# A change to a kernel

A Trainium2 kernel in Tile. Each change is traced through the code before it is run; then its result is given, and at the end why.

## The inputs

From the reference program:

~~~python
D_MODEL = 1024
BATCH = 1
SEQ = 2048
DEPTH = 2
DEC_BATCH = 1
DEC_SEQ = 32
PAST_LEN = 4096
CHUNK = 64
N_A_LAYERS = DEPTH // 2
N_B_LAYERS = DEPTH - N_A_LAYERS
A_HEADS = 8
A_DK = 128
A_DV = 128
A_QK = A_HEADS * A_DK
A_VW = A_HEADS * A_DV
CONV_W = 4
CONV_DIM = 2 * A_QK + A_VW
A_IN = CONV_DIM + A_VW + 2 * A_HEADS
B_Q_HEADS = 16
B_KV_HEADS = 4
B_GROUP = B_Q_HEADS // B_KV_HEADS
B_HD = 64
B_QW = B_Q_HEADS * B_HD
B_KVW = B_KV_HEADS * B_HD
B_IN = 2 * B_QW
WINDOW = 128
WINDOW_CHUNKS = WINDOW // CHUNK
ROPE_DIMS = B_HD // 4
ROPE_THETA = 500000.0
DN_ALPHA = (2 * DEPTH) ** 0.25
DN_BETA = (8 * DEPTH) ** -0.25
LN_EPS = 1e-5
RMS_EPS = 1e-6
kernel_name = 'yoco_gdn_swa_sink_stream_step'
_drawn_inputs = setup_inputs
def setup_inputs(seed: int = 0) -> dict:
    key = jax.random.key(seed)
    ks = jax.random.split(key, 24)
    def nrm(k, shape, scale):
        return jax.random.normal(k, shape, jnp.float32) * scale
    cache_rows = min(WINDOW, PAST_LEN)
    dt = jnp.exp(jax.random.uniform(ks[9], (N_A_LAYERS, A_HEADS), jnp.float32,
                                    minval=math.log(1e-3), maxval=math.log(1e-1)))
    return {
        'x_prompt': nrm(ks[0], (BATCH, SEQ, D_MODEL), 1.0),
        'x_sample': nrm(ks[1], (DEC_BATCH, DEC_SEQ, D_MODEL), 1.0),
        'state_delta': nrm(ks[2], (N_A_LAYERS, DEC_BATCH, A_HEADS, A_DK, A_DV), A_DK ** -0.5),
        'state_conv': nrm(ks[3], (N_A_LAYERS, DEC_BATCH, CONV_W - 1, CONV_DIM), 1.0),
        'cache_k': nrm(ks[4], (DEC_BATCH, cache_rows, B_KV_HEADS, B_HD), 1.0),
        'cache_v': nrm(ks[5], (DEC_BATCH, cache_rows, B_KV_HEADS, B_HD), 1.0),
        'a_w_in': nrm(ks[6], (N_A_LAYERS, D_MODEL, A_IN), D_MODEL ** -0.5),
        'a_conv_w': nrm(ks[7], (N_A_LAYERS, CONV_W, CONV_DIM), CONV_W ** -0.5),
        'a_log': jnp.log(jax.random.uniform(ks[8], (N_A_LAYERS, A_HEADS), jnp.float32, minval=1.0, maxval=16.0)),
        'a_dt_bias': dt + jnp.log(-jnp.expm1(-dt)),
        'a_norm_w': 1.0 + nrm(ks[10], (N_A_LAYERS, A_DV), 0.02),
        'a_w_out': nrm(ks[11], (N_A_LAYERS, A_VW, D_MODEL), (A_VW ** -0.5) * DN_BETA),
        'a_ln_g': 1.0 + nrm(ks[12], (N_A_LAYERS, D_MODEL), 0.02),
        'a_ln_b': nrm(ks[13], (N_A_LAYERS, D_MODEL), 0.02),
        'b_w_kv': nrm(ks[14], (D_MODEL, 2 * B_KVW), D_MODEL ** -0.5),
        'b_w_in': nrm(ks[15], (N_B_LAYERS, D_MODEL, B_IN), D_MODEL ** -0.5),
        'b_sinks': nrm(ks[16], (N_B_LAYERS, B_Q_HEADS), 0.5),
        'b_w_out': nrm(ks[17], (N_B_LAYERS, B_QW, D_MODEL), (B_QW ** -0.5) * DN_BETA),
        'b_ln_g': 1.0 + nrm(ks[18], (N_B_LAYERS, D_MODEL), 0.02),
        'b_ln_b': nrm(ks[19], (N_B_LAYERS, D_MODEL), 0.02),
    }
def setup_inputs(seed=0):
    import zlib
    import numpy as np
    out = dict(_drawn_inputs(seed))
    spreads = {}
    factors = {'a_norm_w': 8.0,
     'a_ln_g': 2.879,
     'a_ln_b': 2.677,
     'b_sinks': 64.0,
     'b_ln_g': 8.416,
     'b_ln_b': 8.252}
    for name, (base, spread) in spreads.items():
        noise = np.random.default_rng([zlib.crc32(name.encode()), seed]).standard_normal(out[name].shape)
        drawn = base * np.exp(spread * noise) if base else spread * noise
        out[name] = __import__('jax').numpy.asarray(drawn.astype(out[name].dtype))
    for name, factor in factors.items():
        out[name] = (out[name] * factor).astype(out[name].dtype)
    return out
~~~

## The kernel

This version passes the check below. Parts that the changes do not touch are left out, as marked.

~~~python
import itertools
import math
from contextlib import ExitStack
import numpy as np
import concourse.bass as bass
import concourse.tile as tile
from concourse import mybir
F32 = mybir.dt.float32
F32R = mybir.dt.float32r
I32 = mybir.dt.int32
AF = mybir.ActivationFunctionType
ALU = mybir.AluOpType
# ... lines 13 to 16 left out
NP = 2048
NS = 32
NT = NP + NS
# ... lines 20 to 24 left out
LN_EPS = 1e-5
# ... lines 26 to 28 left out
def new_pool(tc, es, name, bufs=1, space=None, side=None):
    kw = {"reuse_waits": "tile"}
    if side is not None:
        kw["side"] = side
    if space is not None:
        kw["space"] = space
    return es.enter_context(tc.tile_pool(name=name, bufs=bufs, **kw))
# ... lines 36 to 62 left out
UNITS = [("v", 0), ("k", 0)] + [(c, j) for j in range(4) for c in "qz"]
SLOTS = ("P1", "P2", "P3", "P4", "P5", "P6", "P7", "P8")
SOURCES = {"v": "w_v", "k": "w_k", "q": "b_w_q", "z": "b_w_z"}
def presplit(nc, pool, I, T):
    V = nc.vector
# ... lines 68 to 70 left out
        V.tensor_tensor(out=hl[:, 1], in0=src, in1=hl[:, 0], op=ALU.subtract)
# ... lines 72 to 122 left out
def drain(gen):
    for _ in gen:
        pass
class P1:
    def __init__(self, tc, left, right, mid, I, O, T, G):
        self.nc, self.I, self.O, self.T, self.G = tc.nc, I, O, T, G
# ... lines 129 to 134 left out
        self.one = one = new_pool(tc, mid, "p1_one", 1, side="right")
        self.ppr = new_pool(tc, right, "p1_psr", 4, PSUM, side="right")
        self.pt = new_pool(tc, mid, "p1_pt", 2, PSUM, side="right")
        self.turn = 0
# ... lines 139 to 171 left out
        nc, I, T, G, big, one = self.nc, self.I, self.T, self.G, self.big, self.one
# ... lines 173 to 258 left out
    def block(self, R, w, b):
        ps = self.ps()
        drain(project(self.nc, ps[:, :TB], w, self.x[b]))
# ... lines 262 to 304 left out
    V = nc.vector
# ... lines 306 to 313 left out
    V.tensor_tensor(out=x, in0=abT[:, :, 0:8], in1=bcast(dtb), op=ALU.add)
    V.scalar_tensor_tensor(out=e, in0=x, scalar=-1.0, in1=x, op0=ALU.mult, op1=ALU.min)
    nc.scalar.activation(e, e, AF.Exp)
    V.tensor_scalar(out=s, in0=e, scalar1=2.0, scalar2=None, op0=ALU.add)
    V.reciprocal(out=s, in_=s)
    V.tensor_tensor(out=s, in0=s, in1=e, op=ALU.mult)
    V.tensor_tensor(out=w, in0=s, in1=s, op=ALU.mult)
    V.tensor_scalar(out=r, in0=w, scalar1=1.0 / 15.0, scalar2=None, op0=ALU.mult)
    for c in (13, 11, 9, 7, 5, 3):
        V.scalar_tensor_tensor(out=r, in0=r, scalar=1.0 / c, in1=w, op0=ALU.add, op1=ALU.mult)
    V.tensor_scalar(out=r, in0=r, scalar1=1.0, scalar2=2.0, op0=ALU.add, op1=ALU.mult)
    V.tensor_tensor(out=r, in0=r, in1=s, op=ALU.mult)
    V.scalar_tensor_tensor(out=r, in0=x, scalar=0.0, in1=r, op0=ALU.max, op1=ALU.add)
    V.scalar_tensor_tensor(out=r, in0=r, scalar=-1.0, in1=bcast(al), op0=ALU.mult, op1=ALU.mult)
    nc.gpsimd.memset(G["ekd"][:, NTT - 1, :], 0.0)
    nc.scalar.activation(w, abT[:, :, 8:16], AF.Exp, scale=-1.0)
    V.tensor_scalar(out=w, in0=w, scalar1=1.0, scalar2=None, op0=ALU.add)
    V.reciprocal(out=G["cc"], in_=w)
# ... lines 332 to 345 left out
    V.tensor_tensor(out=gl, in0=gl, in1=gc, op=ALU.subtract)
    nc.scalar.activation(G["ekd"][:, 0:NTT - 1, :], gl[:, 0:NTT - 1, :], AF.Exp)
    nc.scalar.activation(G["ekd"][:32, NTT - 1, :], gl[:32, NTT - 1, :], AF.Exp)
    V.tensor_scalar(out=G["ngc"][:], in0=gc, scalar1=-1.0, scalar2=None, op0=ALU.mult)
# ... lines 350 to 357 left out
    V = nc.vector
# ... lines 359 to 361 left out
    V.tensor_scalar(out=ei, in0=xi, scalar1=23, scalar2=None, op0=ALU.logical_shift_right)
    V.tensor_scalar(out=mi, in0=xi, scalar1=0x7FFFFF, scalar2=0x3F800000, op0=ALU.bitwise_and, op1=ALU.bitwise_or)
    V.tensor_copy(s[:], ei)
    V.tensor_scalar(out=e[:], in0=s[:], scalar1=-127.0, scalar2=math.log(2.0), op0=ALU.add, op1=ALU.mult)
    V.tensor_tensor(out=out, in0=out, in1=e[:], op=ALU.add)
    V.tensor_scalar(out=s[:], in0=m[:], scalar1=1.0, scalar2=None, op0=ALU.add)
    V.reciprocal(out=s[:], in_=s[:])
    V.scalar_tensor_tensor(out=s[:], in0=m[:], scalar=-1.0, in1=s[:], op0=ALU.add, op1=ALU.mult)
    V.tensor_tensor(out=m[:], in0=s[:], in1=s[:], op=ALU.mult)
    V.tensor_scalar(out=r[:], in0=m[:], scalar1=1.0 / 15.0, scalar2=None, op0=ALU.mult)
    for c in (13, 11, 9, 7, 5, 3):
        V.scalar_tensor_tensor(out=r[:], in0=r[:], scalar=1.0 / c, in1=m[:], op0=ALU.add, op1=ALU.mult)
    V.tensor_scalar(out=r[:], in0=r[:], scalar1=1.0, scalar2=2.0, op0=ALU.add, op1=ALU.mult)
    V.tensor_tensor(out=r[:], in0=r[:], in1=s[:], op=ALU.mult)
    V.tensor_tensor(out=out, in0=out, in1=r[:], op=ALU.add)
def norms(nc, G, parts, sel, kind, one, pt):
    V = nc.vector
# ... lines 379 to 385 left out
    V.tensor_scalar(out=x[:].rearrange("p (t h) -> p t h", h=H), in0=pv.rearrange("p h t -> p t h"),
                    scalar1=4e-6, scalar2=None, op0=ALU.add)
    xv = x[:].rearrange("p (t h) -> p t h", h=H)
    if kind == 0:
        V.tensor_scalar(out=G["eq"][:], in0=xv, scalar1=128.0 * RMS_EPS, scalar2=None, op0=ALU.mult)
        return
    rv = rsqrt_power(nc, G, one, x[:], 128, w, "n")[:].rearrange("p (t h) -> p t h", h=H)
    V.scalar_tensor_tensor(out=G["hn"][:], in0=xv, scalar=0.5, in1=rv, op0=ALU.mult, op1=ALU.mult)
    V.reciprocal(out=x[:], in_=x[:])
    V.tensor_tensor(out=G["cc"], in0=G["cc"], in1=xv, op=ALU.mult)
    V.tensor_tensor(out=G["ekd"][:], in0=G["ekd"][:], in1=G["cc"], op=ALU.mult)
    add_log(nc, G["ngc"][:].rearrange("p t h -> p (t h)"), G["cc"].rearrange("p t h -> p (t h)"), one, 128, w)
def rsqrt_power(nc, G, pool, x, n, w, tag, small=0.0):
# ... lines 399 to 405 left out
    def __init__(self, t0, n):
        self.t0, self.n, self.ti, self.ready = t0, n, t0 // 128, False
class Delta:
    SPLIT = 25
    def __init__(self, tc, es, I, O, T, G):
        self.nc, self.I, self.O, self.T, self.G = tc.nc, I, O, T, G
        nc = tc.nc
        R = "right"
        self.one = one = new_pool(tc, es, "d_one", 1, side=R)
        self.two = new_pool(tc, es, "d_two", 2, side=R)
        self.four = new_pool(tc, es, "d_four", 4, side=R)
        self.sml = new_pool(tc, es, "d_sml", 1, side=R)
        self.keep = self.two
        self.pa = new_pool(tc, es, "d_pa", 2, PSUM, side=R)
        self.pb = new_pool(tc, es, "d_pb", 1, PSUM, side=R)
        self.pc = new_pool(tc, es, "d_pc", 2, PSUM, side=R)
        self.pd = new_pool(tc, es, "d_pd", 1, PSUM, side=R)
        self.constants()
        self.ta = one.tile([128, 8, 64], F32, tag="tf", name="ta")
        nc.gpsimd.memset(self.ta[0:32, :, 32:64], 0.0)
        self.ub = one.tile([64, 4, 64], F32, tag="ub", name="ub")
        nc.gpsimd.memset(self.ub[32:64, :, 0:32], 0.0)
        self.yb = one.tile([64, 4, 64], F32, tag="yb", name="yb")
        self.u = one.tile([128, 8, 128], F32, tag="u", name="u")
        nc.gpsimd.memset(self.u[:], 0.0)
        self.y1 = one.tile([128, 8, 32], F32, tag="y1", name="y1")
        self.S = [one.tile([128, 4, 128], F32, tag=f"Sp{q}", name="Sp") for q in range(2)]
        for S in self.S:
            nc.gpsimd.memset(S[:], 0.0)
    def constants(self):
        nc, one = self.nc, self.one
# ... lines 437 to 443 left out
    def load(self, ch, name, halves=(0, 1)):
        nc, T, n = self.nc, self.T, ch.n
        ts = slice(ch.t0, ch.t0 + n)
        pool, tag, bufs = (self.sml, "vz", 5) if name in "vz" else (self.four, name, 5 if name == "q" else 4)
        tiles = ch.__dict__.setdefault(name, [])
        for q in halves:
            hs = slice(q * 4, q * 4 + 4)
# ... lines 451 to 453 left out
            else:
                src = T[name][hs, :, ts].rearrange("h p t -> p h t") if name == "z" else T[name][ch.ti, :, hs, :n]
# ... lines 456 to 458 left out
        nc, V, G = self.nc, self.nc.vector, self.G
# ... lines 460 to 472 left out
    def lower(self, ch):
        nc, V = self.nc, self.nc.vector
# ... lines 475 to 477 left out
        for q in range(2):
            hs = slice(q * 4, q * 4 + 4)
# ... lines 480 to 508 left out
        nc, G, n = self.nc, self.G, ch.n
# ... lines 510 to 521 left out
        nc, G, n = self.nc, self.G, ch.n
# ... lines 523 to 533 left out
        nc, V, n = self.nc, self.nc.vector, ch.n
# ... lines 535 to 556 left out
        nc, V = self.nc, self.nc.vector
# ... lines 558 to 564 left out
    def invert(self, ch):
        nc, V = self.nc, self.nc.vector
# ... lines 567 to 569 left out
        pairs = [(slice(r, r + 32), slice(r + 32, r + 64)) for r in (0, 64)]
# ... lines 571 to 614 left out
        nc, V, n = self.nc, self.nc.vector, ch.n
# ... lines 616 to 621 left out
    def changes(self, ch):
        nc, n = self.nc, ch.n
        ch.vs = []
        for q in range(2):
            vp = self.pc.tile([128, 4, 128], F32, tag="sc", name="vp")
# ... lines 627 to 649 left out
    def advance(self, ch):
        nc, V, G, n = self.nc, self.nc.vector, self.G, ch.n
# ... lines 652 to 657 left out
        for q in range(2):
            for j in range(4):
                h = q * 4 + j
                S = self.S[q][:, j, :]
# ... lines 662 to 686 left out
        nc, V, T, n = self.nc, self.nc.vector, self.T, ch.n
# ... lines 688 to 695 left out
    def run(self, chunks, S, first, second, side, done):
        V, P = self.nc.vector, self.nc.gpsimd
# ... lines 698 to 710 left out
        drain(self.decays(c0))
# ... lines 712 to 720 left out
        drain(self.powers(c0))
        drain(self.fade(c0))
# ... lines 723 to 729 left out
        drain(self.powers(c1))
        drain(self.decays(c2))
# ... lines 732 to 738 left out
        for i in range(len(chunks) + 1):
# ... lines 740 to 745 left out
            vp, a, sq, t = (gen(f, c) for f, c in ((self.changes, ch), (self.advance, ch), (self.squares, ch),
# ... lines 747 to 752 left out
            if n2:
                drain(self.chain(n2, P, 0, self.SPLIT))
# ... lines 755 to 769 left out
            if n2:
                drain(self.powers(n2))
# ... lines 772 to 776 left out
            if not ch:
                self.load(c0, "z")
                drain(self.emit(c0))
# ... lines 780 to 788 left out
            drain(t)
# ... lines 790 to 808 left out
            drain(r)
# ... lines 810 to 828 left out
    def sampled(self, pool):
        S = []
# ... lines 831 to 835 left out
class Ahead(Delta):
    def __init__(self, tc, es, left, I, O, T, G):
        self.nc, self.I, self.O, self.T, self.G = tc.nc, I, O, T, G
        self.keep = new_pool(tc, left, "a_keep", 2, side="left")
        self.one = new_pool(tc, es, "a_one", 1, side="right")
        self.two = self.sml = self.one
        self.four = new_pool(tc, es, "a_four", 2, side="right")
        self.pa = new_pool(tc, es, "a_pa", 2, PSUM, side="right")
        self.constants()
    def inverses(self, chunks):
# ... lines 846 to 851 left out
        for i, (ch, tmp) in enumerate(zip(chunks, tmps)):
            drain(self.decays(tmp))
# ... lines 854 to 857 left out
            drain(low)
# ... lines 859 to 861 left out
            for _ in range(16):
                drain(itertools.islice(chain, 4))
# ... lines 864 to 878 left out
class OutNorm:
    def __init__(self, tc, es, name, side, I, pre, banks, wo, G):
        self.nc = nc = tc.nc
        self.G = G
        self.one = new_pool(tc, es, name + "_one", 1, side=side)
        self.two = new_pool(tc, es, name + "_two", 2, side=side)
        self.pp = new_pool(tc, es, name + "_pp", banks, PSUM, side=side)
        self.tabs = None
        self.tables = lambda: ln_tables(nc, self.one, I[pre + "_ln_g"], I[pre + "_ln_b"])
        self.rest = load_out_weights(nc, self.one, wo, nc.scalar)
        self.w = next(self.rest)
# ... lines 890 to 904 left out
    def tile(self, got, n, tail=False):
        nc, V = self.nc, self.nc.vector
# ... lines 907 to 921 left out
        V.bn_aggr(out=mv[:n], in_=st[:n])
        rs = rsqrt_power(nc, self.G, self.two, mv[:n, 1:2], n, 1, "ln", LN_EPS)
# ... lines 924 to 938 left out
class O1:
    def __init__(self, tc, es, I, O, T, G):
        self.nc, self.I, self.T, self.G = tc.nc, I, T, G
        self.on = OutNorm(tc, es, "o1", "left", I, "a", 2, T["wo"][0], G)
        self.steps = 0
        self.bank = None
    def fetch(self, c0, row, n):
        return self.on.fetch(self.T["g"][c0 // 128, :, :, :n], self.I["x"][row:row + n, :], n)
    def turned(self, h, c0, row, n):
        nc, T = self.nc, self.T
        room = None if self.bank is not None else self.on.one.tile([128, KC, 128], F32, tag="g", name="hT")
        for q in range(2):
# ... lines 951 to 955 left out
            hT = room[:, q * 4:q * 4 + 4] if self.bank is None else self.room()[:]
# ... lines 957 to 959 left out
    def tiles(self, tiles, ready, more):
        late = extra = iter(())
        got = self.fetch(*tiles[0])
        yield 0.0
        got = self.on.split(got, tiles[0][2])
        yield 0.0
        for i, t in enumerate(tiles):
            if i == 8:
                extra = more(0)
            while not all(ready(u) for u in tiles[i + 1:i + 2]):
                yield 1.0
            ahead = self.fetch(*tiles[i + 1]) if i + 1 < len(tiles) else None
            for j, out in enumerate(self.on.tile(got, t[2], True)):
                if isinstance(out, float):
                    yield out
                    next(extra, None)
                    if j == 3 and ahead is not None:
                        ahead = self.on.split(ahead, tiles[i + 1][2])
                    if j >= 6:
                        yield from itertools.islice(late, 1)
            self.nc.sync.dma_start(self.T["h"][t[1]:t[1] + t[2], :], out[:t[2]])
            late = self.turned(out, *t)
            got = ahead
# ... lines 983 to 985 left out
        yield from late
class P2:
    SCALES = {"v": 1.0, "k": 1.0, "q": 0.125, "z": 0.5}
    RING = 12
    PLAIN = (("P1", "P2"), ("P8", "P4"))
    ORDER = ("P1", "P6", "P5", "P7", "P2", "P3", "P4")
# ... lines 992 to 997 stand in the diff
        self.ppr = new_pool(tc, right, "p2_psr", 2, PSUM, side="right")
        self.ppl = None
        self.fine = False
        self.turn = 0
        self.todo, self.second, self.staged = [], [], []
    def load_right(self):
# ... lines 1004 to 1006 left out
        def fetch(k):
            raw = self.wk.tile([128, TB], F32, tag=("ra", "rs")[k % 2], name="act_raw", bufs=4 - k % 2)
            nc.sync.dma_start(raw[:], self.T["hT"][k, :, 0:TB])
            raws.append(raw)
# ... lines 1011 to 1016 left out
            nc.gpsimd.tensor_tensor(out=self.x0[1][k][:], in0=raws[k][:], in1=self.x0[0][k][:], op=ALU.subtract)
            if k + 3 < KC:
                fetch(k + 3)
# ... lines 1020 to 1025 stand in the diff
    def high(self, name, k, src):
        h, l = (self.resl.tile([128, TB], F32R, tag=f"{name}{s}{k}", name="xs_" + s) for s in "hl")
        self.nc.scalar.copy(h[:], src[:])
        self.x[name][k] = h, l
    def low(self, name, k, src, sub):
        h, l = self.x[name][k]
        sub.tensor_tensor(out=l[:], in0=src[:], in1=h[:], op=ALU.subtract)
    def fetch(self, ph, k):
        t0 = (2 * ph - 1) * TB
        raw = {}
        for h, b in ((0, 0), (0, 1), (1, 1), (1, 0)):
            raw[h, b] = t = self.stg.tile([128, TB], F32, tag=f"s{h}{b}", name=f"b{h + 1}{b + 1}")
            self.nc.sync.dma_start(t[:], self.T["hT"][4 * h + k, :, t0 + b * TB:t0 + b * TB + TB])
        self.staged.append(raw)
    def load_pair(self, ph):
        nc, V = self.nc, self.nc.vector
# ... lines 1042 to 1050 left out
        def first(k):
            b11, b12, b21, b22 = quads(k)
            self.high("P1", k, b11)
            sum(b12, b22, b12, ALU.subtract)
            self.high("P3", k, b22)
            self.low("P3", k, b22, V)
            self.low("P1", k, b11, V)
            self.high("P2", k, b21)
            self.low("P2", k, b21, V)
# ... lines 1060 to 1076 left out
        first(0)
        yield
        for k in range(4):
            second(k)
            yield
            if k < 3:
                first(k + 1)
# ... lines 1084 to 1089 left out
    def load(self, most=2):
        for _ in range(most):
            if self.loads and len(self.held) < self.RING:
                what, slot = self.loads.pop(0)
                w = self.wp.tile([128, 2, 4, 128], F32R, tag="w", name="w")
                if what is None:
                    flat = w[:].rearrange("p s k c -> p (s k c)")
                    self.nc.scalar.dma_start(flat.bitcast(F32), self.T["wo"][1][slot // 2, :, slot % 2])
                    self.out.append(flat)
                else:
                    src = self.T["w2"][UNITS.index(what[:2]), SLOTS.index(slot)]
                    self.nc.scalar.dma_start(w[:].rearrange("p s k c -> p s (k c)").bitcast(F32), src)
                self.held.append((what, slot, w))
    def weight(self, what, slot):
        whose, which, w = self.held.pop(0)
        assert (whose, which) == (what, slot)
        return w
# ... lines 1107 to 1113 stand in the diff
            xh, xl = x[k]
            nc.tensor.matmul(ps, w[:, 0, k], xh[:], start=first and k == 0, stop=False, skip_group_check=True)
            nc.tensor.matmul(ps, w[:, 0, k], xl[:], start=False, stop=False, skip_group_check=True)
            nc.tensor.matmul(ps, w[:, 1, k], xh[:], start=False, stop=last and k == 3, skip_group_check=True)
    def units(self, units):
        self.loads = [(u, s) for u in units for s in self.slots(u)] + [(None, i) for i in range(self.RING)]
# ... lines 1120 to 1124 left out
    def after(self):
# ... lines 1126 to 1128 left out
        for _ in range(2):
            if self.todo:
                then = self.todo.pop(0)()
                if then is not None:
                    self.second.append(then)
# ... lines 1134 to 1136 left out
    def plain(self, unit):
        kind, j, _ = unit
# ... lines 1139 to 1156 left out
    def winograd(self, unit):
        kind, j, ph = unit
        nc, V, x = self.nc, self.nc.vector, self.x
# ... lines 1160 to 1162 left out
        def new(tag):
            pool, bufs = (self.wk, 4) if tag == "ra" else (self.resl, 1)
# ... lines 1165 to 1209 left out
    def post(self, kind, i, a, t0, cs, off):
        nc, V, O, T = self.nc, self.nc.vector, self.O, self.T
        ts = slice(t0, t0 + TB)
        def gate():
            s = self.wk.tile([128, TB], F32, tag="rs", name="zs")
# ... lines 1215 to 1217 left out
        def turn():
            tr = self.right_ps()[:].rearrange("p (t c) -> p t c", t=4)
            va = self.wk.tile([128, TB], F32, tag="rs", name="va")
            vb = self.wk.tile([128, TB], F32, tag="rs", name="vb")
            vt = va[:, 0:384].rearrange("p (t c) -> p t c", t=3)
            for t in range(4):
                m = min(128, TB - t * 128)
                nc.tensor.transpose(tr[:m, t, :], a[:, t * 128:t * 128 + m], self.G["ident"][:, :])
            nc.scalar.copy(vt, tr[:, 0:3, :])
            nc.scalar.copy(vb[:TB - 384, 0:128], tr[:TB - 384, 3, :])
            cs = slice(i * 128, i * 128 + 128)
            nc.sync.dma_start(T["bv"][t0:t0 + 384, cs].rearrange("(t p) c -> p t c", p=128), vt)
            nc.sync.dma_start(T["bv"][t0 + 384:t0 + TB, cs], vb[:TB - 384, 0:128])
        def rope():
            s = self.wk.tile([128, TB], F32, tag="rs", name="rs")
            V.stream_shuffle(s[:], a[:], [(i + 8) % 16 if i < 16 else i for i in range(32)])
            cos, sin = (c[:, off:off + TB] for c in cs)
# ... lines 1235 to 1237 left out
        def add(s):
            V.tensor_tensor(out=a[:], in0=a[:], in1=s[:], op=ALU.add)
            nc.sync.dma_start(T["bk" if kind == "k" else "bq"][i, :, ts], a[:])
            if kind == "k" and t0 + TB == NT:
                nc.scalar.dma_start(O["k_last"][i, :, :], a[:, TB - 160:TB])
# ... lines 1243 to 1249 stand in the diff
        self.one = one = new_pool(tc, left, "t_one", 1, side=L)
        self.two = new_pool(tc, left, "t_two", 2, side=L)
        self.thr = new_pool(tc, left, "t_thr", 3, side=L)
        self.ps_s = new_pool(tc, left, "t_ps", 2, PSUM, side=L)
        self.ps_t = [new_pool(tc, left, "t_pt", 1, PSUM, side=L)]
        self.ps_o = new_pool(tc, left, "t_po", 1, PSUM, side=L)
        self.turns = 0
# ... lines 1257 to 1276 stand in the diff
        self.otwo = new_pool(tc, right, "u_two", 2, side=R)
        self.oone = new_pool(tc, right, "u_one", 1, side=R)
        self.pp = new_pool(tc, right, "u_pp", 1, PSUM, side=R)
        self.ps_t.append(new_pool(tc, right, "u_pt", 1, PSUM, side=R))
# ... lines 1281 to 1287 left out
    def load_k(self, a, z):
        src = self.T["bk"][:, :, a * 64:z * 64].rearrange("a p t -> p a t")
        self.nc.sync.dma_start(self.kT[:, :, a * 64:z * 64], src)
    def load_v(self, a, z):
# ... lines 1292 to 1303 stand in the diff
        self.turns += 1
        return self.ps_t[self.turns % len(self.ps_t)].tile([128, 3, 128], F32, tag="tr", name="tr")
    def start(self, n):
        nc, T, two = self.nc, self.T, self.two
        key = n if n == "s" else n // 2
        if key in self.data:
# ... lines 1310 to 1317 stand in the diff
            nc.sync.dma_start(self.ks[:, :, 0:128], self.I["cache_kT"].rearrange("a p t -> p a t"))
            nc.sync.dma_start(self.ks[:, :, 128:160], T["bk"][:, :, NP:NT].rearrange("a p t -> p a t"))
            self.vc = one.tile([128, 256], F32, tag="vc", name="vc")
            nc.sync.dma_start(self.vc[:], self.I["cache_v"])
# ... lines 1322 to 1331 stand in the diff
        return self.data[key]
    @staticmethod
    def keys(n):
        c0 = max(0, n - 2)
        nk = (n - c0 + 1) * 64
        pair = None if n == 0 else (n // 2 - 1 + n % 2)
        one = None if n == 1 else n if n % 2 == 0 else n - 2
        at = 0 if pair is None else (pair * 2 - c0) * 64
        return c0 * 64, nk, pair, at, one, 0 if one is None else (one - c0) * 64
    def scores(self, n):
        nc, V, thr = self.nc, self.nc.vector, self.thr
        qs = self.start(n)[0]
        tiles = []
        for p in range(2):
            S = self.scores_tile()
            if n == "s":
                for half in range(2):
                    hs = slice(half * 64, half * 64 + 64)
                    nc.tensor.matmul(S[:, half, 0, :160], qs[hs, p * 4:p * 4 + 4, :], self.ks[hs, p, :],
                                     start=True, stop=True)
# ... lines 1352 to 1362 stand in the diff
            nm, es_ = (thr.tile([128, 4], F32, tag=t, name=t, bufs=4) for t in ("nm", "es"))
            V.tensor_reduce(out=nm[:, :c], in_=S, axis=AX.X, op=ALU.max, negate=True)
            V.tensor_tensor(out=nm[:, :c], in0=nm[:, :c], in1=sink, op=ALU.min)
            V.tensor_tensor(out=es_[:, :c], in0=nm[:, :c], in1=sink, op=ALU.subtract)
            self.probs[n, p] = S, nm, es_
    def exps(self, n, p):
        nc, thr = self.nc, self.thr
        S, nm, es_ = self.probs[n, p]
        c, nk = S.shape[1:]
        P = thr.tile([128, 4, 192], F32, tag="P", name="P")
        sm = thr.tile([128, 4], F32, tag="sm", name="sm", bufs=4)
        for u in range(c):
            nc.scalar.activation(P[:, u, :nk], S[:, u, :], AF.Exp, bias=nm[:, u:u + 1], scale=1.0,
                                 accum_out=sm[:, u:u + 1])
        nc.scalar.activation(es_[:, :c], es_[:, :c], AF.Exp)
        self.probs[n, p] = P, sm, es_, c, nk
    def norm(self, n, p):
        nc, V, thr = self.nc, self.nc.vector, self.thr
        P, sm, es_, c, nk = self.probs[n, p]
        V.tensor_tensor(out=sm[:, :c], in0=sm[:, :c], in1=es_[:, :c], op=ALU.add)
        V.reciprocal(out=sm[:, :c], in_=sm[:, :c])
        def scale(out, part, f):
            nc.gpsimd.tensor_tensor(out=out, in0=part, in1=f, op=ALU.mult)
        one = None
        if n == "s":
            scale(P[:, :2, :nk], P[:, :2, :nk], sm[:, :2].unsqueeze(2).to_broadcast([128, 2, nk]))
        else:
            _, _, pair, at, single, off = self.keys(n)
            if pair is not None:
# ... lines 1392 to 1398 stand in the diff
        self.probs[n, p] = P, one
    def turn(self, n, p):
        nc, V, thr, ident = self.nc, self.nc.vector, self.thr, self.G["ident"]
        P, single = self.probs.pop((n, p))
        pt = thr.tile([128, 6, 128], F32, tag="pt", name="pt")
        self.turned[n, p] = pt
        if n == "s":
            for half in range(2):
                tr = self.turn_tile()
                nc.tensor.transpose(tr[:, 0, :], P[:, half, 0:128], ident[:, :])
                nc.tensor.transpose(tr[:32, 1, :], P[:, half, 128:160], ident[:, :])
                nc.scalar.copy(pt[:, 2 * half, :], tr[:, 0, :])
                V.tensor_copy(pt[:32, 2 * half + 1, :], tr[:32, 1, :])
                yield
            return
        _, _, pair, at, one, _ = self.keys(n)
        src = []
        if pair is not None:
            src += [(c, P[:, c, at:at + 128]) for c in range(4)]
        if one is not None:
            src += [(4 + u, single[:, u].rearrange("r h k -> r (h k)")) for u in range(2)]
        for copy in (nc.scalar.copy, V.tensor_copy):
            now, src = src[:3], src[3:]
            if now:
                tr = self.turn_tile()
                for i, (_, a) in enumerate(now):
                    nc.tensor.transpose(tr[:, i, :], a, ident[:, :])
                c = now[0][0]
                copy(pt[:, c:c + len(now), :], tr[:, :len(now), :])
            yield
    def values(self, n):
# ... lines 1430 to 1435 stand in the diff
                for half in range(2):
                    gs = slice((p * 2 + half) * 64, (p * 2 + half) * 64 + 64)
                    oo = ot[half * 64:half * 64 + 64, p, 0:128]
                    nc.tensor.matmul(oo, self.vc[:, gs], pt[:, 2 * half, :], start=True, stop=False)
                    nc.tensor.matmul(oo, self.vn[:, gs], pt[:32, 2 * half + 1, :], start=False, stop=True)
                of = ot[:, p, 0:128].rearrange("p (t k) -> p t k", t=4)
                sl = slice(0, NS)
            else:
                _, _, pair, _, one, _ = self.keys(n)
                if pair is not None:
                    for h in range(2):
                        hs = slice(h * 64, h * 64 + 64)
                        nc.tensor.matmul(ot[hs, p], self.vp[:, pair, p * 128 + h * 64:p * 128 + h * 64 + 64],
                                         pt[:, 2 * h:2 * h + 2, :], start=True, stop=one is None)
                if one is not None:
                    for h in range(2):
                        hs = slice(h * 64, h * 64 + 64)
                        nc.tensor.matmul(ot[hs, p], self.vd[:, one, p, hs], pt[:, 4:6, :],
# ... lines 1454 to 1473 stand in the diff
                yield
            else:
                for i, step in enumerate(itertools.chain(self.turn(self.prev, 0), self.turn(self.prev, 1))):
                    if i == 1:
                        self.exps(n, 1)
# ... lines 1479 to 1486 stand in the diff
            self.scores(n)
            self.exps(n, 0)
        next(self.out)
        drain(self.turn(m, 0))
        if n is not None:
            self.exps(n, 1)
            self.norm(n, 0)
        next(self.out)
        drain(self.turn(m, 1))
        if n is not None:
            self.norm(n, 1)
        next(self.out)
        next(self.out)
        self.values(m)
    def rest(self):
        self.beside(None)
        self.late = True
        drain(self.out)
        for f in self.todo:
            f()
    def ready(self):
        nc, pool = self.nc, self.otwo
        t0, n, graw = self.pend.pop(0)
        r = pool.tile([128, D], F32, tag="r", name="r")
        nc.sync.dma_start(r[:n], self.T["h"][t0:t0 + n, :])
        ghi = pool.tile([128, KC, 128], F32R, tag="g_hi", name="g_hi")
        glo = pool.tile([128, KC, 128], F32R, tag="g_lo", name="g_lo")
# ... lines 1514 to 1521 stand in the diff
            for j in self.finish(*got, last):
                if j == 2:
                    for f in self.todo:
                        f()
                    self.todo = []
                if j >= 4 and ahead is None and self.pend:
                    ahead = self.ready()
                yield
            got = ahead
    def finish(self, t0, n, r, ghi, glo, tail):
        nc, V, pool = self.nc, self.nc.vector, self.otwo
        st = pool.tile([128, 2, 6], F32, tag="st", name="st")
        w, tabs = self.w, self.tabs
        both = self.scores_tile() if self.late else None
        for c in range(2):
            cs = slice(c * 512, c * 512 + 512)
# ... lines 1538 to 1552 left out
        V.bn_aggr(out=mv[:n], in_=st[:n])
        rs = rsqrt_power(nc, self.G, pool, mv[:n, 1:2], n, 1, "ln", LN_EPS)
# ... lines 1555 to 1573 left out
class Filler:
    def __init__(self, gen):
        self.gen, self.owed, self.done = gen, 0.0, False
# ... lines 1577 to 1587 left out
def program(tc, I, O, T, G):
    nc = tc.nc
    left, right, mid = ExitStack(), ExitStack(), ExitStack()
# ... lines 1591 to 1594 left out
    chunks = [Chunk(NP, NS)] + [Chunk(t * 128, 128) for t in range(16)]
    zs = p1.z((0, 1, 2), zp, ("zth", "z"), p1.ps, p1.gate)
    ahead = Ahead(tc, mid, left, I, O, T, G).inverses(chunks[:2])
    ET = mybir.EngineType
    with tc.manual_schedule(engines={ET.PE, ET.DVE, ET.Activation}):
        for n in ahead:
            drain(itertools.islice(zs, n))
        drain(zs)
# ... lines 1603 to 1605 left out
    right.close()
    delta = Delta(tc, right, I, O, T, G)
    S = delta.sampled(zp)
    sent = set()
    o1 = []
    def gated():
        yield from p1.z((3, 4), zp, ("zth", "z"), p1.left_ps, kept)
        left.close()
        o1.append(O1(tc, left, I, O, T, G))
    def side():
        if o1:
            next(o1[0].on.rest, None)
# ... lines 1618 to 1620 left out
    def both(a, b):
        for _ in a:
            drain(itertools.islice(b, 2))
        drain(b)
    def outputs():
        tiles = [(t * 128, t * 128, min(128, NT - t * 128)) for t in range(NTT)]
        yield from o1[0].tiles(tiles, lambda t: t[0] in sent, more)
    def more(i):
        if i == 0:
            yield from p2[0].load_right()
            fill.append(p2[0].units(sequence))
            next(fill[0])
        else:
            if i == 1:
                for k in range(3):
# ... lines 1636 to 1642 stand in the diff
    first, second = Filler(gated()), Filler(outputs())
    def done(ch):
        sent.add(ch.t0)
    with tc.manual_schedule(engines={ET.PE, ET.DVE, ET.Activation}):
        delta.run(chunks, S, first, second, side, done)
    right.close()
    ring = ExitStack()
    p2.append(P2(tc, ring, right, mid, I, O, T, G))
    o1[0].room = p2[0].spare
    o1[0].bank = p2[0].right_ps
    with tc.manual_schedule(engines={ET.PE, ET.DVE, ET.Activation}):
        second.rest()
    left.close()
    p2 = p2[0]
    p2.open_left(left)
    late = fill[0]
    with tc.manual_schedule(engines={ET.PE, ET.DVE, ET.Activation, ET.Pool}):
        both(itertools.islice(late, 10), p2.load_pair(1))
        drain(itertools.islice(late, 49))
        for k in range(3):
# ... lines 1663 to 1689 stand in the diff
            att.beside(n)
        att.rest()
    left.close()
    right.close()
    ring.close()
def make_consts(tc, I, pool):
    nc = tc.nc
    G = {}
# ... lines 1698 to 1702 left out
        G[name] = pool.tile([128, NTT, H], F32, tag=name, name="t_" + name)
    return G
OUT_SHAPES = {
# ... lines 1706 to 1712 left out
    "y": (NT, D),
# ... lines 1714 to 1782 left out
def kernel(**inputs):
# ... lines 1784 to 1787 left out
    arrays, I, O = {}, {}, {}
# ... lines 1789 to 1791 left out
    for k, shape in OUT_SHAPES.items():
        O[k] = nc.dram_tensor(f"out_{k}", shape, F32, kind="ExternalOutput").ap()
# ... lines 1794 to 1809 left out
    outs = (
# ... lines 1811 to 1822 left out
~~~

## The check

Each version is built for the chip and then run in the instruction-level simulator with its race detector on. The run must end, and the outputs must be finite and agree with the reference within bounds. A version can fail by a data race, a semaphore race, a deadlock, NaN or inf, wrong values, a read of memory that it has not written, or a refusal by the build. The simulator fills memory that was never written with NaN and refuses most reads of bytes that still belong to an earlier tile. Tile gives a tile its slot at its first write; tiles of one tag take their slots in the order in which the code first writes them, while other ready work may be reordered; a deadlock over slots is found when the kernel is built.

## Change 1, to the kernel above

~~~diff
--- before.py
+++ after.py
@@ -992,6 +992,18 @@
     def __init__(self, tc, ring, right, mid, I, O, T, G):
         self.tc, self.nc, self.I, self.O, self.T, self.G = tc, tc.nc, I, O, T, G
         self.wp = new_pool(tc, ring, "p2_w", self.RING, side="right")
+        self.kp = new_pool(tc, ring, "p2_keep", 1, side="right")
+        nsk = self.kp.tile([128, 8], F32, tag="nsk", name="nsk")
+        sks = self.kp.tile([128, 4], F32, tag="sks", name="sks")
+        for i in range(2):
+            self.nc.sync.dma_start(nsk[i * 64:i * 64 + 64, :], I["sinks"][i].partition_broadcast(64))
+        for i in range(4):
+            self.nc.sync.dma_start(sks[i * 32:i * 32 + 32, :], I["sinks_s"][i].partition_broadcast(32))
+        for t in (nsk, sks):
+            self.nc.gpsimd.tensor_scalar(out=t[:], in0=t[:], scalar1=-1.0, scalar2=None, op0=ALU.mult)
+        kTa = self.kp.tile([128, 2, 256], F32, tag="kTa", name="kTa")
+        self.keep = self.queries, kTa, nsk, sks
+        self.ahead = {}
         self.res = new_pool(tc, right, "p2_res", 1, side="right")
         self.wk = new_pool(tc, right, "p2_wk", 3, side="right")
         self.stg = new_pool(tc, mid, "p2_stg", 3, side="right")
@@ -1020,6 +1032,24 @@
         self.cs0 = [self.res.tile([128, TB], F32, tag=c, name=c + "0") for c in ("cos", "sin")]
         for t, c in zip(self.cs0, ("cos", "sin")):
             nc.sync.dma_start(t[:], self.I[c][:, 0:TB])
+    def queries(self, n):
+        if n not in self.ahead:
+            nc, T = self.nc, self.T
+            if n == "s":
+                qs = self.kp.tile([128, 8, NS], F32, tag="qs", name="qs", bufs=2)
+                nc.sync.dma_start(qs[:], T["bq"][:, :, NP:NT].rearrange("h p t -> p h t"))
+            else:
+                qs = self.kp.tile([128, 2, 8, 64], F32, tag="qs", name="qs", bufs=2)
+                for i in range(2):
+                    tk = (n + i) * 64
+                    nc.sync.dma_start(qs[:, i], T["bq"][:, :, tk:tk + 64].rearrange("h p t -> p h t"))
+            self.ahead[n] = qs
+        return self.ahead[n]
+    def first_keys(self):
+        src = self.T["bk"][:, :, 512:768].rearrange("a p t -> p a t")
+        self.nc.sync.dma_start(self.keep[1][:], src)
+        self.queries(10)
+        self.queries(12)
     def open_left(self, left):
         self.resl = new_pool(self.tc, left, "p2_resl", 1, side="left")
         self.ppl = new_pool(self.tc, left, "p2_psl", 6, PSUM, side="left")
@@ -1107,7 +1137,7 @@
     def right_ps(self):
         return self.ppr.tile([128, 512], F32, tag="ps", name="ps")
     def spare(self):
-        return self.wk.tile([128, 4, 128], F32, tag="hT", name="hT", bufs=2)
+        return self.wk.tile([128, 4, 128], F32, tag="rs", name="hT")
     def product(self, ps, w, x, first, last, ks=range(4)):
         nc = self.nc
         for k in ks:
@@ -1243,7 +1273,8 @@
                 nc.scalar.dma_start(O["s_kT"][i, :, 96:128], a[:, TB - NS:TB])
         self.todo.append({"z": gate, "v": lambda: turn}.get(kind, rope))
 class Attention:
-    def __init__(self, tc, left, I, O, T, G):
+    def __init__(self, tc, left, keep, I, O, T, G):
+        self.keep = keep
         self.tc, self.nc, self.I, self.O, self.T, self.G = tc, tc.nc, I, O, T, G
         nc, V = tc.nc, tc.nc.vector
         L = "left"
@@ -1257,20 +1288,10 @@
         self.kT = one.tile([128, 2, NP], F32, tag="kT", name="kT")
         self.vd = one.tile([128, 32, 2, 128], F32, tag="vd", name="vd")
         self.vp = one.tile([128, 16, 256], F32, tag="vp", name="vp")
+        self.qs, self.kTa, self.nsk, self.sks = keep
         self.pend, self.todo, self.prev = [], [], None
         self.data, self.probs, self.turned = {}, {}, {}
         self.late = False
-        self.out = self.outs()
-    def sinks(self):
-        nc, V, I, one = self.nc, self.nc.vector, self.I, self.one
-        self.nsk = one.tile([128, 8], F32, tag="nsk", name="nsk")
-        self.sks = one.tile([128, 4], F32, tag="sks", name="sks")
-        for i in range(2):
-            nc.sync.dma_start(self.nsk[i * 64:i * 64 + 64, :], I["sinks"][i].partition_broadcast(64))
-        for i in range(4):
-            nc.sync.dma_start(self.sks[i * 32:i * 32 + 32, :], I["sinks_s"][i].partition_broadcast(32))
-        V.tensor_scalar(out=self.nsk[:], in0=self.nsk[:], scalar1=-1.0, scalar2=None, op0=ALU.mult)
-        V.tensor_scalar(out=self.sks[:], in0=self.sks[:], scalar1=-1.0, scalar2=None, op0=ALU.mult)
     def open_right(self, right, pieces):
         nc, tc = self.nc, self.tc
         R = "right"
@@ -1292,12 +1313,12 @@
         nc, T = self.nc, self.T
         both = T["bv"][a * 64:z * 64, :].rearrange("(c k) d -> k c d", k=128)
         nc.sync.dma_start(self.vp[:, a // 2:z // 2, :], both)
-        src = T["bv"][0:NP, :].rearrange("(c k) (p d) -> k c p d", k=64, p=2)
-        for i in range(2):
-            rows, off = slice(i * 64, i * 64 + 64), slice(64 - i * 64, 128 - i * 64)
+        for h in range(2):
+            rows, off = slice(h * 64, h * 64 + 64), slice(64 - h * 64, 128 - h * 64)
             nc.gpsimd.memset(self.vd[rows, a:z, :, off], 0.0)
-            for p in range(2):
-                nc.sync.dma_start(self.vd[rows, a:z, p, rows], src[:, a:z, p, rows])
+            for odd in range(2):
+                src = self.vp[odd * 64:odd * 64 + 64, a // 2:z // 2, :].rearrange("k b (p h d) -> k b p h d", p=2, h=2)
+                nc.gpsimd.tensor_copy(self.vd[rows, a + odd:z:2, :, rows], src[:, :, :, h])
     def scores_tile(self):
         return self.ps_s.tile([128, 2, 2, 256], F32, tag="S", name="S")
     def turn_tile(self):
@@ -1310,8 +1331,7 @@
             return self.data[key]
         zs = two.tile([128, 8, 128], F32, tag="zs", name="zs")
         if n == "s":
-            qs = two.tile([128, 8, NS], F32, tag="qs", name="qs")
-            nc.sync.dma_start(qs[:], T["bq"][:, :, NP:NT].rearrange("h p t -> p h t"))
+            qs = self.qs(n)
             nc.sync.dma_start(zs[:, :, :NS], T["bz"][:, :, NP:NT].rearrange("h p t -> p h t"))
             one = self.one
             self.ks = one.tile([128, 2, 160], F32, tag="ks", name="ks")
@@ -1322,10 +1342,7 @@
             self.vn = one.tile([32, 256], F32, tag="vn", name="vn")
             nc.sync.dma_start(self.vn[:], T["bv"][NP:NT, :])
         else:
-            qs = two.tile([128, 2, 8, 64], F32, tag="qs", name="qs")
-            for i in range(2):
-                tk = (n + i) * 64
-                nc.sync.dma_start(qs[:, i], T["bq"][:, :, tk:tk + 64].rearrange("h p t -> p h t"))
+            qs = self.qs(n)
             nc.sync.dma_start(zs[:], T["bz"][:, :, n * 64:n * 64 + 128].rearrange("h p t -> p h t"))
         graw = self.thr.tile([128, 8, 128], F32, tag="graw", name="graw", bufs=4)
         self.data[key] = qs, zs, graw
@@ -1352,11 +1369,14 @@
                 tiles.append((S[:, :, 0, :160], self.sks[:, p * 2:p * 2 + 2]))
             else:
                 k0, nk = self.keys(n)[:2]
+                kT = self.kT
+                if 10 <= n < 12:
+                    kT, k0 = self.kTa, k0 - 512
                 for u in range(2):
                     for half in range(2):
                         hs = slice(half * 64, half * 64 + 64)
                         nc.tensor.matmul(S[:, half, u, :nk], qs[hs, n % 2, p * 4 + 2 * u:p * 4 + 2 * u + 2, :],
-                                         self.kT[hs, p, k0:k0 + nk], start=True, stop=True)
+                                         kT[hs, p, k0:k0 + nk], start=True, stop=True)
                 tiles.append((S[:, :, :, :nk].rearrange("r h u k -> r (h u) k"), self.nsk[:, p * 4:p * 4 + 4]))
         for p, (S, sink) in enumerate(tiles):
             c = S.shape[1]
@@ -1392,7 +1412,7 @@
                 part = P[:, :, at:at + 128]
                 scale(part, part, sm[:].unsqueeze(2).to_broadcast([128, 4, 128]))
             if single is not None:
-                one = thr.tile([128, 2, 2, 64], F32, tag="P1", name="P1", bufs=4)
+                one = thr.tile([128, 2, 2, 64], F32, tag="P1", name="P1")
                 f = sm[:].rearrange("r (h u) -> r h u", u=2).unsqueeze(3).to_broadcast([128, 2, 2, 64])
                 scale(one[:].rearrange("r u h k -> r h u k"),
                       P[:, :, off:off + 64].rearrange("r (h u) k -> r h u k", h=2), f)
@@ -1430,6 +1450,7 @@
         nc, V = self.nc, self.nc.vector
         _, zs, graw = self.start(n)
         ot = self.ps_o.tile([128, 2, 256], F32, tag="ot", name="ot")
+        gated = []
         for p in range(2):
             pt = self.turned.pop((n, p))
             if n == "s":
@@ -1454,20 +1475,22 @@
                                          start=pair is None, stop=True)
                 of = ot[:, p].rearrange("q (t k) -> q t k", t=4)
                 sl = slice((n % 2) * 64, (n % 2) * 64 + 64)
+            gated.append((p, of))
+        for p, of in gated:
             V.tensor_tensor(out=graw[:, p * 4:p * 4 + 4, sl], in0=of, in1=zs[:, p * 4:p * 4 + 4, sl], op=ALU.mult)
         if n == "s":
             self.pend.append((NP, NS, graw))
         elif n % 2 == 1:
             self.pend.append(((n - 1) * 64, 128, graw))
-    def opening(self, chunks, wait):
-        for _ in range(wait):
-            yield
+    def opening(self, chunks):
+        yield
+        yield
         for n in chunks:
             self.scores(n)
             self.exps(n, 0)
             if self.prev is None:
                 self.exps(n, 1)
-                for _ in range(4):
+                for _ in range(5):
                     yield
                 self.norm(n, 0)
                 self.norm(n, 1)
@@ -1479,8 +1502,24 @@
                     yield
                     if i >= 2:
                         self.norm(n, i - 2)
+                yield
                 self.values(self.prev)
             self.prev = n
+        yield
+    def first(self, n):
+        m, self.prev = self.prev, n
+        got = self.ready()
+        self.out = self.outs(got)
+        self.scores(n)
+        self.exps(n, 0)
+        drain(self.turn(m, 0))
+        self.exps(n, 1)
+        self.norm(n, 0)
+        drain(self.turn(m, 1))
+        self.norm(n, 1)
+        for _ in range(4):
+            next(self.out)
+        self.values(m)
     def beside(self, n):
         m, self.prev = self.prev, n
         if n is not None:
@@ -1514,8 +1553,7 @@
         nc.scalar.copy(ghi[:, :, :n], graw[:, :, :n])
         nc.gpsimd.tensor_tensor(out=glo[:, :, :n], in0=graw[:, :, :n], in1=ghi[:, :, :n], op=ALU.subtract)
         return t0, n, r, ghi, glo
-    def outs(self):
-        got = self.ready()
+    def outs(self, got):
         while got is not None:
             ahead = None
             last = self.late and not self.pend
@@ -1636,7 +1674,7 @@
                     p2[0].fetch(1, k)
             yield from itertools.islice(fill[0], 2 * i)
     p2, fill = [], []
-    pairs = [("v", 0), ("z", 0), ("k", 0), ("z", 1), ("q", 0), ("z", 2), ("q", 1), ("z", 3), ("q", 2), ("q", 3)]
+    pairs = [("v", 0), ("z", 0), ("k", 0), ("q", 0), ("z", 1), ("q", 1), ("z", 2), ("q", 2), ("q", 3), ("z", 3)]
     sequence = [("z", j, 0) for j in range(4)] + [p + (1,) for p in pairs]
     sequence += [("v", 0, 0), ("k", 0, 0), ("q", 0, 0)] + [p + (2,) for p in pairs]
     sequence += [("q", j, 0) for j in range(1, 4)]
@@ -1663,27 +1701,31 @@
             p2.fetch(2, k)
         drain(itertools.islice(late, 21))
         both(itertools.islice(late, 12), p2.load_pair(2))
-        drain(itertools.islice(late, 70))
+        drain(itertools.islice(late, 35))
+        p2.first_keys()
+        drain(itertools.islice(late, 35))
         p2.rest()
     p2.ppl = None
     left.close()
     mid.close()
-    att = Attention(tc, left, I, O, T, G)
+    att = Attention(tc, left, p2.keep, I, O, T, G)
     order = list(range(10, 32)) + ["s"] + list(range(10))
     p2.fine = True
     with tc.manual_schedule(engines={ET.PE, ET.DVE, ET.Activation}):
-        att.load_k(8, 14)
-        att.start(10)
-        att.sinks()
-        for a, z in ((14, 18), (18, 24), (24, 32)):
-            att.load_v(a - (6 if a == 14 else 0), z)
-            att.load_k(a, z)
-        for _ in att.opening([order.pop(0) for _ in range(4)], 6):
+        att.load_k(10, 14)
+        att.load_v(8, 14)
+        loads = iter(((14, 18), (18, 24), (24, 32)))
+        for i, _ in enumerate(att.opening([order.pop(0) for _ in range(4)])):
             drain(itertools.islice(late, 1))
+            if i in (8, 13, 18):
+                a, z = next(loads)
+                att.load_k(a, z)
+                att.load_v(a, z)
         drain(late)
         p2.rest()
         right.close()
         att.open_right(right, p2.out)
+        att.first(order.pop(0))
         att.load_k(0, 8)
         att.load_v(0, 8)
         for n in order:
~~~

### Trace

1. The diff, hunk by hunk.
 - `P2.__init__`: new ring pool `p2_keep` with `nsk`, `sks`, `kTa` [128,2,256]; sinks loaded by DMA and negated on GpSimd.
 - `queries`, `first_keys`: `qs` moves into `p2_keep` with bufs=2; `kTa` takes `bk` tokens 512:768.
 - `spare`: the `hT` tile moves to tag `rs`.
 - `Attention.__init__`: takes `keep`; `sinks()` goes.
 - `load_v`: `vd` is filled by GpSimd copies from `vp` instead of DMAs.
 - `start`: `qs` comes from `self.qs(n)`.
 - `scores`: chunks 10 and 11 use `kTa`.
 - `norm`: `P1` goes from 4 bufs to the pool's 3.
 - `values`: both gate multiplies follow both sets of matmuls in `ot`.
 - `opening`, `first`, `outs(got)`: changed yields and a new first step.
 - `program`: pair order, `first_keys` between two 35-step drains, `load_k(10, 14)`, `load_v(8, 14)`, later loads at i = 8, 13, 18.

2. Are the sinks written before use? Both halves of `nsk` (0:64, 64:128) and all four quarters of `sks` are loaded, then `gpsimd.tensor_scalar` negates them in SBUF, which GpSimd may access. `scores` reads them much later through the same tile objects. Closed by those DMA lines.

3. Do the early DRAM reads find their data? TB is 416 (`TB - 384` is 32 rows, and five blocks make 2080). Phase 1 starts at `(2 * 1 - 1) * 416` = 416 and covers 416:1248. `first_keys` needs `bk` 512:768, and `queries(10)` and `queries(12)` need `bq` 640:896. All lie in phase 1. The new `pairs` still names k0 and q0..q3 in phase 1, and `first_keys` comes well into phase 2. Tokens 0:416, which `late` finishes afterwards, are not touched.

4. Can the `qs` ring of two deadlock? Tiles 10 and 12 fill it. `start(11)` and `start(13)` hit `data`, and tile 14 needs only the last read of tile 10, in `scores(11)`, which is issued before `first(14)`. "s" is smaller and follows the same ring. No cycle here.

5. Does `spare` under `rs` exhaust three slots? `load_right` alternates `ra` and `rs`, with three loads ahead, so at most two raw `rs` tiles are live; each `hT` is filled and sent out before the next. Slots come from a free pool, so one remaining slot serves. The gate's `s` tiles are likewise short-lived. Part of that loop is left out; the printed lines show no cycle.

6. Is `vd` still right? Old: `vd[i*64+k, c, p, i*64+d] = bv[c*64+k, p*128+i*64+d]`. New: `vp[odd*64+k, b, p*128+h*64+d]` holds token `(2b+odd)*64+k` and goes to chunk `a+odd+2(b-a/2)`, which is the same chunk. For a=8, z=14, each parity has three chunks: 8,10,12 and 9,11,13. All `a` are even. The shapes are [64,3,2,64] on both sides, SBUF to SBUF. The other half is zeroed by the memset. Values agree.

7. Does delaying the multiplies in `values` disturb `ot`? [128,2,256] fp32 is 2048 bytes, one bank. The p=1 `start` matmuls clear written-bits over the bank, but the PSUM page of the Trainium skill says that only bits are cleared, not data, and p=0's accumulation is finished by then. The multiply therefore reads intact sums.

8. Does `P1` with three slots hold? In `beside`, `norm(n, 0)` follows `turn(m, 0)`, so live tiles are (m,1) and (n,0); `norm(n, 1)` follows `turn(m, 1)`. In `opening` the live set is the same at i=2. In `first`, both norms follow the matching turns. Three suffice.

9. Yields in `opening`: indices 0,1; then 2..6 and 7; then five each for 11, 12 and 13 (8..12, 13..17, 18..22); then 23. Triggers 8, 13 and 18 are all reached, so chunks 14:32 are loaded before `first(14)`. `values(11)` has filled `pend` before `first` calls `ready`. The four `next(self.out)` calls match a `beside`. This holds.

10. Which `kT` columns are written now? `kT` is [128,2,2048] in the new left pool. Writers are the `load_k` calls only: (10,14), (14,18), (18,24), (24,32), (0,8). In columns: 640:896, 896:1152, 1152:1536, 1536:2048, 0:512. Before the change the first call was `att.load_k(8, 14)`, columns 512:896. Columns 512:640, chunks 8 and 9, have no writer; their keys went only to `kTa`.

11. Who reads `kT` columns 512:640? First trips: `scores(10)` has c0=8, k0=512, moved to `kTa` 0:192; `scores(11)` has k0=576, moved to `kTa` 64:256. `scores(12)` has k0=640, nk=192, columns 640:832, written. A middle trip, n=20: c0=18, columns 1152:1344, written. Last trips: `order` ends in `range(10)`. For n=8, `keys` gives c0=6, k0=384, nk=192, so columns 384:576. The test `10 <= n < 12` is false, so `kT[hs, p, 384:576]` is the moving operand and 512:576 was never written. For n=9, k0=448 and columns 448:640 are read, with 512:640 unwritten.

12. Could another line fill them? `first_keys` writes `self.keep[1]` and, through `queries`, two `qs` tiles, all separate from `kT`. The printed `for n in order` loop only calls `beside`. Seven lines of `open_right` are left out, but the diff does not alter them. Values are unaffected, since `load_v(8, 14)` keeps the old lower bound; only the key load lost two chunks.

13. Weighing: the copies, rings, PSUM reuse and generator counts hold on the printed lines. The right-side growth in the P2 phase is some 10 KiB for `p2_keep` and about 1 KiB for the larger `rs` slots, less the freed `hT` slots, and its total cannot be formed. The unwritten columns are met on every schedule at `scores(8)`, whose bytes are either never written or left from the closed left pools. The forecast is a refused or poisoned read there, ahead of any numerical comparison.

Verdict before the run: it reads memory that it has not written, or goes out of bounds (chance of passing: 4 in 100).

### Result

The version read memory that it had not written, or went out of bounds.

~~~text
RuntimeError: Attempt to read data for sbuf tensor kT_17934 (id: 1922) accessed memory that's potentially conflicting with
  - cos_16186 (line 1074, 
~~~

## Trying a fix

Steps 10 and 11 found it: columns 512:640 of `kT` have no writer. The message's `kT_17934` (id 1922) is the tensor read; `cos_16186` and line 1074, where the message is cut, belong to the earlier tile whose bytes are still there.

~~~diff
--- before.py
+++ after.py
@@ -1727,5 +1727,5 @@
         att.open_right(right, p2.out)
         att.first(order.pop(0))
-        att.load_k(0, 8)
+        att.load_k(0, 10)
         att.load_v(0, 8)
         for n in order:
~~~

`load_k(0, 10)` writes columns 0:640, so the five loads cover all 2048 columns before `scores(8)` and `scores(9)`, while the shortened first load and `kTa` stay. No earlier score reads 0:640 of `kT`: `scores(12)` starts at 640. No tile, slot or yield is added. What remains is a numerical fault or a race that the refused read hid, in the new `vd` copies or the `opening` order; that seems unlikely. Chance of passing: 88 in 100.

The patched version passed the check.

The run confirms that with columns 512:640 loaded the refused read is gone and the outputs agree; the patched version was not run on a chip. It cures the fault without extra ordering and keeps the shortened first load and `kTa`. No part of the change is given up, and `load_v(8, 14)` with `load_v(0, 8)` leaves no like gap. The `vd` copies and new yields were not tested alone.

## Why change 1 failed

The deciding rule is the stated check's: most reads of bytes that still belong to an earlier tile are refused, and for a matmul's moving operand, as here, every byte that is read must have been written through the tile that reads it. Before the change `att.load_k(8, 14)` protected these reads. On a chip the fault would be real too: no line puts those keys in `kT`, so the queries of chunks 8 and 9 would be scored in part against leftover bytes (not run).

The trace in hindsight. The forecast was right. Steps 10 and 11 decided it, by listing the column ranges of the `load_k` calls and following n = 8 and n = 9 to the end of `order`; both hold when recounted. The phase-2 timing in step 3, the raw-tile loop in step 5 and the space total in step 13 rest partly on left-out lines. The patched version keeps the `kTa` path, the `vd` copies, the three `P1` slots and the delayed multiplies, and differs only in one load bound, so the check raised nothing against them; that settles nothing about the chip.

To carry over. When a change redirects some reads of a buffer to a copy and narrows the buffer's load to match, compute the ranges read by every other iteration, including those that run last in a reordered loop, and match them against the union of the remaining writes.
